# A change to a kernel

A Trainium2 kernel in Tile. Each change is traced through the code before it is run; then its result is given, and at the end why.

## The inputs

From the reference program:

~~~python
D_MODEL = 1024
BATCH = 1
SEQ = 512
DEPTH = 2
GRID_W = 64
CHUNK = 128
EPS = 1e-6
MIX_WIDTH = D_MODEL
RET_HEADS = 8
RET_DH = (MIX_WIDTH // 2) // RET_HEADS
RET_WIDTH = RET_HEADS * RET_DH
ROPE_BASE = 10000.0
NA_HEADS = 8
NA_DH = (MIX_WIDTH // 2) // NA_HEADS
NA_WIDTH = NA_HEADS * NA_DH
NA_WIN_R = 8
NA_WIN_C = 16
NA_QBLK = 16
AB_IN_DIM = 4 * RET_WIDTH + 3 * NA_WIDTH
SSD_INNER = 2 * D_MODEL
SSD_HEADDIM = 64
SSD_HEADS = SSD_INNER // SSD_HEADDIM
SSD_GROUPS = 4
SSD_HPG = SSD_HEADS // SSD_GROUPS
SSD_STATE = 128
SSD_CONV = 5
SSD_XBC = SSD_INNER + 2 * SSD_GROUPS * SSD_STATE
SSD_IN_DIM = SSD_INNER + SSD_XBC + 2 * SSD_HEADS
FFN_DIM = 2816
FFN_CONV = 3
N_EVEN = (DEPTH + 1) // 2
N_ODD = DEPTH // 2
CHUNK_2 = 64
N_MIXERS = 4
N_A = len(range(0, DEPTH, N_MIXERS))
N_B = len(range(1, DEPTH, N_MIXERS))
N_C = len(range(2, DEPTH, N_MIXERS))
N_D = len(range(3, DEPTH, N_MIXERS))
Q_BLOCK = 128
MLA_HEADS = 16
MLA_NOPE = 64
MLA_ROPE = 32
MLA_V = 64
def setup_inputs(seed=0):
    out = dict(first_inputs(seed))
    for name, value in second_inputs(seed + 1).items():
        if name != "x":
            out[name + "_2"] = value
    return out
def setup_inputs(seed=0):
    import zlib
    import numpy as np
    out = dict(_drawn_inputs(seed))
    spreads = {}
    factors = {'c_conv_b': 2.952,
     'norm_mix_2': 6.07,
     'norm_ffn_2': 3.682,
     'mla_q_norm_2': 8.0,
     'mla_kv_norm_2': 8.0,
     'mla_q_gain_2': 8.0,
     'mla_k_gain_2': 8.0,
     'mlstm_head_norm_2': 8.0}
    for name, (base, spread) in spreads.items():
        noise = np.random.default_rng([zlib.crc32(name.encode()), seed]).standard_normal(out[name].shape)
        drawn = base * np.exp(spread * noise) if base else spread * noise
        out[name] = __import__('jax').numpy.asarray(drawn.astype(out[name].dtype))
    for name, factor in factors.items():
        out[name] = (out[name] * factor).astype(out[name].dtype)
    return out
~~~

## The kernel

This version passes the check below. Parts that the changes do not touch are left out, as marked.

~~~python
from collections import deque
from contextlib import ExitStack
import numpy as np
import concourse.bacc as bacc
import concourse.bass as bass
import concourse.tile as tile
from concourse import mybir
from concourse.bass_utils import run_bass_kernel_spmd
F32 = mybir.dt.float32
F32R = mybir.dt.float32r
BF16 = mybir.dt.bfloat16
I32 = mybir.dt.int32
# ... lines 13 to 17 left out
P = 128
S = 512
D = 1024
KB = D // P
FF = 2816
FB = FF // P
# ... lines 24 to 26 left out
SLOT = 516
NSLOT = 78
def _layout(items):
    at, off = {}, 0
    for name, width in items:
        at[name] = (off, off + width)
# ... lines 33 to 103 left out
def pack(i):
# ... lines 105 to 110 left out
    na = np.concatenate([2048 + 512 * j + 128 * p + np.arange(128) for p in range(4) for j in range(3)])
# ... lines 112 to 149 left out
    a["w_if"] = _packT(i["mlstm_w_if_2"][0], np.tile(np.arange(8), 16))
# ... lines 151 to 158 left out
    for n, g in enumerate(gs):
# ... lines 160 to 169 left out
    put("qn", _cols(i["mla_q_norm_2"][0]))
# ... lines 171 to 181 left out
def weave(main, fill, ratio=1.0):
    tm = tf = 0.0
    live = True
    for c in main:
        tm += c
        while live and tf < tm * ratio:
            try:
                tf += next(fill)
            except StopIteration:
                live = False
        yield c
    if live:
        yield from fill
def chain(*gens):
    for g in gens:
        yield from g
def drain(*gens):
# ... lines 199 to 204 stand in the diff
        nc = self.nc
        def pool(name, bufs, **k):
            return ctx.enter_context(tc.tile_pool(name=name, bufs=bufs, **k))
        self.cp = pool("c", 1)
        self.wp = pool("w", 3)
        self.sp = pool("s", 1)
        self.mp = pool("m", 3)
        self.pp = pool("pp", 1, space=PSUM)
        self.dp = pool("dr", 1, space=DRAM)
        self.slots = deque(range(NSLOT))
        self.banks = deque(range(8))
        self.own = {}
        self.n = 0
        self.low = NSLOT
        self.prm = self.cp.tile([P, NPRM], F32, name="prm")
        self.cst = self.cp.tile([P, NCST], F32, name="cst")
        self.ones = self.cp.tile([P, P], F32, name="ones")
        self.idb = self.cp.tile([P, P], BF16, name="idb")
        self.mlab = self.cp.tile([P, P], BF16, name="mlab")
        self.mupb = self.cp.tile([P, P], BF16, name="mupb")
        self.mlowb = self.cp.tile([P, P], BF16, name="mlowb")
        self.sel = self.cp.tile([P, 64], F32R, name="sel")
# ... lines 227 to 229 left out
        nc.vector.tensor_copy(self.idb, self.c("id"))
# ... lines 231 to 233 left out
        nc.vector.tensor_add(self.sel, self.c("id")[:, 0:64], self.c("id")[:, 64:128])
    def p(self, name):
        s, e = PRM[name]
        return self.prm[:, s:e]
# ... lines 238 to 240 left out
    def T(self, *shape, dt=F32):
        shape = shape or (S,)
        i = self.slots.popleft()
        self.low = min(self.low, len(self.slots))
        self.n += 1
        full = self.sp.tile([P, SLOT], dt, tag=f"S{i}", name=f"v{self.n}")
        w = int(np.prod(shape))
        t = full[:, :w]
        if len(shape) == 2:
            t = t.rearrange("p (a b) -> p a b", b=shape[1])
        elif len(shape) == 3:
            t = t.rearrange("p (a b c) -> p a b c", b=shape[1], c=shape[2])
        self.own[id(t)] = (i, t)
        return t
    def R(self, *shape):
        return self.T(*shape, dt=F32R)
    def rel(self, *ts):
        for t in ts:
            if isinstance(t, (list, tuple)):
                self.rel(*t)
            else:
                self.slots.append(self.own.pop(id(t))[0])
    def bank(self):
        i = self.banks.popleft()
        self.n += 1
        t = self.pp.tile([P, S], F32, tag=f"B{i}", name=f"b{self.n}")
        self.own[id(t)] = (i, t)
        return t
    def brel(self, *ts):
        for t in ts:
            self.banks.append(self.own.pop(id(t))[0])
    def sm(self, tag, *shape, bufs=None):
        w = int(np.prod(shape))
        t = self.mp.tile([P, w], F32, tag=tag, name=f"{tag}_{self.n}", bufs=bufs)
        self.n += 1
        if len(shape) == 2:
            t = t.rearrange("p (a b) -> p a b", b=shape[1])
# ... lines 278 to 286 stand in the diff
        else:
# ... lines 288 to 294 stand in the diff
        self.nc.gpsimd.tensor_add(out, x, y)
    def wload(self, src):
        nc = self.nc
        w = src.shape[-1]
        self.n += 1
        raw = self.wp.tile([P, 1024], F32, tag="raw", name=f"wr{self.n}")[:, :w]
        hi = self.wp.tile([P, 1024], F32R, tag="whi", name=f"wh{self.n}")[:, :w]
        lo = self.wp.tile([P, 1024], F32R, tag="wlo", name=f"wl{self.n}")[:, :w]
        nc.sync.dma_start(out=raw, in_=src)
        nc.scalar.activation(hi, raw, AF.Copy)
        self.sub(lo, raw, hi.bitcast(F32))
        return hi, lo
    def mm3(self, ps, lh, ll, rh, rl, start, stop):
        mm = self.nc.tensor.matmul
# ... lines 309 to 314 stand in the diff
            ps = self.bank()
            parts = -(-kb // 8)
            k0 = 0
            for c in range(parts):
                kn = (kb - k0 + parts - c - 1) // (parts - c)
                wh, wl = self.wload(w[n][:, k0 * P:(k0 + kn) * P])
                for k in range(kn):
                    s = slice(k * P, (k + 1) * P)
                    kk = k0 + k
                    self.mm3(ps, wh[:, s], wl[:, s], xh[kk], xl[kk], kk == 0, kk == kb - 1)
                k0 += kn
                if c < parts - 1:
                    yield 0.648 * kn
            evac(n, ps)
            self.brel(ps)
            yield 0.648 * kn
    def gemm_N(self, w, kper, nc_, kb, X, evac, before=None, keep=False):
        xh, xl = X
        ps = [self.bank() for _ in range(4)]
        for ch in range(kb // kper):
            wh, wl = self.wload(w[ch])
            for kk in range(kper):
# ... lines 337 to 339 left out
                s = slice(kk * nc_, (kk + 1) * nc_)
                for tb in range(4):
                    t = slice(tb * P, (tb + 1) * P)
                    self.mm3(ps[tb][:, :nc_], xh[k][:, t], xl[k][:, t], wh[:, s], wl[:, s], k == 0, k == kb - 1)
            if ch == kb // kper - 1:
                evac(ps)
# ... lines 346 to 359 stand in the diff
        shape = list(out.shape)[1:]
        w = int(np.prod(shape))
        v, t = self.sm(f"nv{w}", *shape, bufs=2), self.sm(f"nt{w}", *shape, bufs=2)
        nc.vector.tensor_scalar(out=v, in0=src, scalar1=scale, scalar2=EPS, op0=ALU.mult, op1=ALU.add)
        nc.vector.tensor_scalar(out=t.bitcast(I32), in0=v.bitcast(I32), scalar1=1, scalar2=None,
                                op0=ALU.logical_shift_right)
        nc.vector.tensor_scalar(out=out.bitcast(I32), in0=t.bitcast(I32), scalar1=-1, scalar2=0x5F3759DF,
                                op0=ALU.mult, op1=ALU.add)
        for _ in range(3):
# ... lines 369 to 383 stand in the diff
    def bcast_sb(self, col):
        b = self.bcast(col)
        t = self.T()
# ... lines 387 to 405 stand in the diff
        u, s, s2, q = t
        nc.vector.scalar_tensor_tensor(out=u, in0=v, scalar=-1.0, in1=v, op0=ALU.mult, op1=ALU.min)
        nc.scalar.activation(u, u, AF.Exp)
        nc.vector.tensor_scalar_add(s, u, 2.0)
# ... lines 410 to 413 left out
        for k in (15, 13, 11, 9, 7, 5, 3):
            nc.vector.scalar_tensor_tensor(out=q, in0=q, scalar=1.0 / k, in1=s2, op0=ALU.add, op1=ALU.mult)
        nc.vector.scalar_tensor_tensor(out=q, in0=q, scalar=1.0, in1=s, op0=ALU.add, op1=ALU.mult)
        nc.vector.tensor_scalar(out=s, in0=v, scalar1=0.0, scalar2=0.5, op0=ALU.max, op1=ALU.mult)
# ... lines 418 to 449 stand in the diff
            self.brel(b)
    def spill(self, x, name):
        d = self.dp.tile([KB, P, S], F32, name=name)
        for k in range(KB):
# ... lines 454 to 456 left out
    def reload(self, xd):
        x = []
        for k in range(KB):
            t = self.T()
# ... lines 461 to 488 stand in the diff
            X[0].append(h)
            X[1].append(l)
            self.square(sqs, x[k], k)
        return f
    def mixer0(self, x, xd):
        nc = self.nc
        X, sqs = ([], []), []
        cs0, rampl, rampr = self.T(NCS0), self.T(384), self.T(384)
        held = []
        drain(self.gemm_N(self.a["w_rq"], 2, 512, KB, X, held.extend, self.first_rows(x, "g0", X, sqs), keep=True))
# ... lines 499 to 501 left out
        rc = self.rcol(sqs, D, "rc0")
        self.rel(sqs, x)
        rb = self.bcast_sb(rc)
        rc8 = self.sm("rc08", 4, bufs=1)
        nc.vector.tensor_scalar_mul(rc8, rc, 0.125)
# ... lines 507 to 514 left out
        def rot(nm, r):
            def f(ps):
                out = []
                for tb in range(4):
                    t = self.T(8, 2, 32)
                    nc.scalar.activation(t, ps[tb], AF.Copy, scale=r[:, tb:tb + 1])
                    cb = cos[:, tb:tb + 1, :].to_broadcast([P, 16, 32])
                    sb = sin[:, tb:tb + 1, :].to_broadcast([P, 8, 32])
                    o, s1 = self.T(8, 2, 32), self.T(8, 2, 32)
                    nc.vector.tensor_mul(o.rearrange("p a b c -> p (a b) c"), t.rearrange("p a b c -> p (a b) c"), cb)
                    nc.vector.tensor_mul(s1[:, :, 0, :], t[:, :, 1, :], sb)
                    nc.vector.tensor_mul(s1[:, :, 1, :], t[:, :, 0, :], sb)
                    nc.vector.tensor_sub(o[:, :, 0, :], o[:, :, 0, :], s1[:, :, 0, :])
                    nc.vector.tensor_add(o[:, :, 1, :], o[:, :, 1, :], s1[:, :, 1, :])
                    self.rel(t, s1)
                    out.append(o)
                nat[nm] = out
            return f
        V = {}
        def vev(ps):
            for tb in range(4):
# ... lines 536 to 543 left out
                for hf in range(2):
                    hi, lo = self.R(2, 3, 64), self.R(2, 3, 64)
                    src = vc[:, 4 * hf:4 * hf + 4, :].rearrange("p (q b) c -> p q b c", b=2)
# ... lines 547 to 554 left out
        def ret_pair(p):
# ... lines 556 to 567 left out
            Y = self.bank()
            first = True
            for hh in range(2):
# ... lines 571 to 580 left out
                for lb in range(4):
# ... lines 582 to 591 left out
                    wh, wl = self.R(), self.R()
# ... lines 593 to 604 left out
            sq, ys = self.T(), self.T()
# ... lines 606 to 618 left out
                nc.tensor.matmul(b[:, tb * P:(tb + 1) * P], re[:, tb].rearrange("p a b -> p (a b)"), self.c("id"),
                                 start=True, stop=True)
# ... lines 621 to 637 left out
        na = {}
        def naev(n, ps):
            p, j = divmod(n, 3)
            if j < 2:
# ... lines 642 to 647 left out
                hi, lo = self.R(), self.R()
# ... lines 649 to 653 left out
            else:
# ... lines 655 to 661 left out
                for hf in range(2):
                    b = self.bank()
                    src = w[hf].rearrange("p a b c -> p (a b c)")
                    for j in range(4):
                        nc.tensor.transpose(b[:, j * P:(j + 1) * P], src[:, j * P:(j + 1) * P], self.c("id"))
# ... lines 667 to 670 left out
        def na_pair(p):
            (qh, ql), (kh, kl), vn = na[p, 0], na[p, 1], na[p, 2]
            Ob = self.bank()
            for hf in range(2):
                for hh in range(2):
# ... lines 676 to 699 left out
                    b = self.bank()
# ... lines 701 to 707 left out
                    for j in range(2):
                        cb = 2 * hf + j
                        for kk in range(2):
                            nc.tensor.matmul(Ob[o, cb * P:(cb + 1) * P], vn[hf][:, 2 * j + kk, o], pt[:, 2 * j + kk],
                                             start=hf == 0 and j == 0 and kk == 0, stop=hf == 1 and j == 1 and kk == 1)
                    self.rel(pt)
                    yield 3.0
            self.rel(qh, ql, kh, kl, vn)
            hi, lo = self.R(), self.R()
            src = Ob.rearrange("p (b r c) -> p r b c", b=4, c=16)
            v4 = lambda t: t.rearrange("p (r b c) -> p r b c", b=4, c=16)
            nc.scalar.activation(v4(hi), src, AF.Copy)
            nc.vector.tensor_sub(v4(lo), src, v4(hi.bitcast(F32)))
            self.brel(Ob)
            O[4 + p] = (hi, lo)
            yield 1.0
        def nag(p):
            yield from self.gemm_T(self.a["w_na"], 3 * p, 3 * p + 3, KB, X, naev)
        rot("rq", rc)(held)
        self.brel(*held)
        drain(self.gemm_N(self.a["w_rk"], 2, 512, KB, X, rot("rk", rc8)),
              self.gemm_N(self.a["w_rv"], 2, 512, KB, X, vev))
        drain(weave(chain(ret_pair(0), ret_pair(1), ret_pair(2), ret_pair(3)),
                    chain(nag(0), nag(1)), 0.55))
        self.rel(list(V.values()), nat["rq"], nat["rk"], cs0, rampl, rampr)
        drain(weave(chain(na_pair(0), na_pair(1)), chain(nag(2), nag(3)), 1.2))
        drain(weave(chain(na_pair(2), na_pair(3)), self.gemm_T(self.a["w_rg"], 0, 4, KB, X, rgev), 0.8))
# ... lines 735 to 747 stand in the diff
        us = {}
        H = ([], [])
        def ev(n, ps):
            h, u = self.T(), self.T()
            q = prm[:, n]
            nc.vector.tensor_mul(h, ps, rb)
            nc.scalar.activation(u, h, AF.Identity, scale=q[:, 1:2], bias=q[:, 3:4])
            nc.vector.scalar_tensor_tensor(out=u[:, 1:], in0=h[:, :S - 1], scalar=q[:, 0:1], in1=u[:, 1:],
                                           op0=ALU.mult, op1=ALU.add)
            nc.vector.scalar_tensor_tensor(out=u[:, :S - 1], in0=h[:, 1:], scalar=q[:, 2:3], in1=u[:, :S - 1],
                                           op0=ALU.mult, op1=ALU.add)
            self.rel(h)
            us[n % 2] = u
            if n % 2:
                ge = self.T()
                nc.scalar.activation(ge, us[0], AF.Gelu_apprx_tanh)
                nc.vector.tensor_mul(ge, ge, us[1])
                hi, lo = self.split(ge)
                H[0].append(hi)
# ... lines 767 to 783 stand in the diff
        nat = {n: self.T(4, 64) for n in ("sl", "ecs", "tw", "dec")}
        hl = self.R()
        def dtev(n, ps):
            t = self.T()
            nc.vector.tensor_mul(t, ps, rb)
            nc.scalar.activation(t, t, AF.Identity, bias=self.p("dtb"))
            b = self.bank()
            for tb in range(4):
                nc.tensor.transpose(b[:, tb * P:(tb + 1) * P], t[:, tb * P:(tb + 1) * P], self.c("id"))
# ... lines 793 to 801 left out
            nc.vector.scalar_tensor_tensor(out=la, in0=d3, scalar=-1.0, in1=ea.unsqueeze(1).to_broadcast([P, 4, 64]),
                                           op0=ALU.mult, op1=ALU.mult)
            b = self.bank()
# ... lines 805 to 822 left out
            b = self.bank()
            for c in range(4):
                nc.tensor.transpose(b[:, c * P:(c + 1) * P], c2[:, c].rearrange("p a b -> p (a b)"), self.c("id"))
# ... lines 826 to 830 left out
        def xev(n, ps):
# ... lines 832 to 860 left out
                nc.tensor.transpose(b[:, c * P:(c + 1) * P], src(c), self.c("id"))
            return b
        Y = {}
        def scan(g):
# ... lines 865 to 891 left out
            xs, hs, H = {}, {}, [None, None]
# ... lines 893 to 935 left out
            W = {}
# ... lines 937 to 953 left out
            sqs = []
            yb = {}
            def intra(i):
# ... lines 957 to 971 left out
                y, y2, sq = self.T(), self.T(), self.T()
# ... lines 973 to 978 left out
                nc.scalar.activation(sq, y2, AF.Square)
                Y[g, pr] = self.split(y2, self.p("cng")[:, n:n + 1])
                self.rel(y2)
                if pr in (1, 2):
                    self.pool_add(sqs[0], sqs[0], sq)
                    self.rel(sq)
                else:
                    sqs.append(sq)
            weigh(0, 0)
            weigh(1, 0)
            yield 2.0
            for n in range(3):
                for d in range(2):
# ... lines 992 to 994 left out
                    yield 3.0
# ... lines 996 to 999 left out
            yield 2.0
# ... lines 1001 to 1003 left out
            yield 2.0
            decay(1)
            yield 3.0
            for i in range(8):
                if i + 2 < 8:
                    decay(i + 2)
                yield 1.5
                intra(i)
                yield 2.5
            self.rel(cb, xn, inter)
            rg = self.rcol(sqs, 512, f"rg{g}")
            self.rel(sqs)
            Y[g, "r"] = self.bcast_sb(rg)
# ... lines 1017 to 1062 stand in the diff
            self.nc.vector.tensor_add(t, x[n], ps)
            self.rel(x[n])
            x[n] = t
        return f
    def mla(self, x):
# ... lines 1068 to 1074 stand in the diff
        cq, ckv = ([], []), ([], [])
        kr = self.T(4, 32)
        ssr = self.sm("ssr", 4, bufs=1)
        def lat(nm, dst, gain):
            def f(n, ps):
                t = self.T()
                nc.scalar.activation(t, ps, AF.Square)
                sq[nm].append(t)
                h, l = self.split(ps, self.p(gain)[:, n:n + 1])
                dst[0].append(h)
                dst[1].append(l)
            return f
# ... lines 1087 to 1089 left out
        def krev(n, ps):
            t = self.T()
            nc.vector.tensor_mul(t, ps, rb)
            b = self.bank()
            for tb in range(4):
                nc.tensor.transpose(b[:, tb * P:(tb + 1) * P], t[:, tb * P:(tb + 1) * P], self.c("id"))
            self.rel(t)
            u, w, v = self.T(4, 32), self.T(4, 32), self.T(4, 32)
            nc.scalar.activation(u, b.rearrange("p (t h) -> p t h", h=P)[:, :, 0:32], AF.Copy)
            self.brel(b)
            nc.scalar.activation(w, u, AF.Square)
            nc.vector.tensor_reduce(out=ssr, in_=w, op=ALU.add, axis=AX.X)
            nc.vector.tensor_mul(u, u, kg.unsqueeze(1).to_broadcast([P, 4, 32]))
            nc.vector.tensor_mul(w[:, :, 0:16], u[:, :, 0:16], cos)
            nc.vector.tensor_mul(w[:, :, 16:32], u[:, :, 16:32], cos)
            nc.vector.tensor_mul(v[:, :, 0:16], u[:, :, 16:32], sin)
            nc.vector.tensor_mul(v[:, :, 16:32], u[:, :, 0:16], sin)
            nc.vector.tensor_sub(kr[:, :, 0:16], w[:, :, 0:16], v[:, :, 0:16])
            nc.vector.tensor_add(kr[:, :, 16:32], w[:, :, 16:32], v[:, :, 16:32])
            self.rel(u, v, w)
# ... lines 1110 to 1117 stand in the diff
            b, v = self.colsum(sq[nm])
            self.rel(sq[nm])
            nc.vector.tensor_mul(r, v[:, :, 0], r2)
            self.brel(b)
            self.rsqrt(r, r, 1.0 / dim)
            nc.vector.tensor_mul(r, r, rc)
            nc.vector.tensor_mul(rr, r, r)
        self.rel(X, rb)
        qg = self.p("qgain")
        tabs = self.T(4, 4, 16)
        for n, (t, g) in enumerate(((cos, 0), (cos, 1), (self.c("nsin2").rearrange("p (t c) -> p t c", c=16), 1), (sin, 0))):
            nc.gpsimd.tensor_mul(tabs[:, :, n], t, qg[:, 16 * g:16 * g + 16].unsqueeze(1).to_broadcast([P, 4, 16]))
        Q = {}
        def nat(w, nc_, kb, C):
            W = [self.wload(w[:, k * nc_:min(kb, k + 2) * nc_]) for k in range(0, kb, 2)]
            for tb in range(4):
                ps = self.bank()
                t = slice(tb * P, (tb + 1) * P)
                for k in range(kb):
                    wh, wl = W[k // 2]
                    s = slice(k % 2 * nc_, (k % 2 + 1) * nc_)
                    self.mm3(ps[:, :nc_], C[0][k][:, t], C[1][k][:, t], wh[:, s], wl[:, s], k == 0, k == kb - 1)
                yield tb, ps
                self.brel(ps)
        def proj(qd):
            ss = self.sm("qss", 4, 4, bufs=2)
            Q[qd, "q"] = []
            for tb, ps in nat(self.a["w_uq"][qd], 384, 3, cq):
# ... lines 1146 to 1148 left out
                nc.scalar.activation(s, pv, AF.Square)
# ... lines 1150 to 1157 left out
                Q[qd, "q"].append(o)
# ... lines 1159 to 1167 left out
            for tb, ps in nat(self.a["w_ukv"][qd], 512, 2, ckv):
# ... lines 1169 to 1175 left out
                hi, lo = self.R(2, 3, 64), self.R(2, 3, 64)
                nc.gpsimd.memset(hi[:, :, 1, :].bitcast(F32), 0.0)
                nc.gpsimd.memset(lo[:, :, 1, :].bitcast(F32), 0.0)
                src = ps[:, 256:512].rearrange("p (q b c) -> p q b c", b=2, c=64)
                r = rkv[:, tb:tb + 1]
                hs, ls = hi[:, :, 0:3:2, :], lo[:, :, 0:3:2, :]
# ... lines 1182 to 1201 left out
        def load(h):
            qd, hh = divmod(h, 4)
            qk = []
            for nm in ("q", "k"):
                b = self.bank()
                for tb in range(4):
                    nc.tensor.transpose(b[:96, tb * P:(tb + 1) * P], Q[qd, nm][tb][:, hh, :], self.c("id"))
                hi, lo = self.R(), self.R()
# ... lines 1210 to 1246 left out
                nc.tensor.transpose(b[:, qb * P:(qb + 1) * P], Pn[qb][:, kb * P:(kb + 1) * P], self.c("id"))
# ... lines 1248 to 1255 left out
        def value(h, kb):
# ... lines 1257 to 1265 left out
            if kb == 3:
                self.rel(hd[h][2])
                if hh == 1:
                    hi, lo = self.split(ob[pr])
# ... lines 1270 to 1274 left out
        def pre_o():
            for n in range(KB):
                ps = self.bank()
                wh, wl = self.wload(self.a["w_o2"][n][:, 0:6 * P])
# ... lines 1279 to 1283 left out
                yield 3.9
        def take(gen, n):
            for _ in range(n):
                next(gen, None)
        drain(proj(0))
# ... lines 1289 to 1291 left out
        for u in range(64 + LV + 1):
# ... lines 1293 to 1299 left out
            if u == 50:
                self.rel(cq, ckv, kr, tabs)
                x.clear()
                x.extend(self.reload(xd))
# ... lines 1304 to 1306 left out
            if u + 3 < 64 and (u + 3) % 4 == 0:
                if (u + 3) % 16 == 0:
                    drain(gens[(u + 3) // 16])
# ... lines 1310 to 1312 left out
        drain(fo)
        for n in range(KB):
            ps = self.bank()
            if n % 4 == 0:
                wh, wl = self.wload(self.a["w_o2b"][n // 4])
            for k in range(2):
                s = slice((2 * (n % 4) + k) * P, (2 * (n % 4) + k + 1) * P)
                self.mm3(ps, wh[:, s], wl[:, s], O[0][6 + k], O[1][6 + k], k == 0, k == 1)
            self.resid(x)(n, ps)
            self.brel(ps)
        self.rel(O)
        return x
# ... lines 1325 to 1331 stand in the diff
        for hf in range(2):
            H = ([], [])
            def ev(n, ps):
                t, h = self.T(), self.T()
                nc.scalar.activation(t, ps, AF.Relu)
                nc.vector.tensor_mul(h, t, t)
                hi, lo = self.split(h)
                H[0].append(hi)
                H[1].append(lo)
                self.rel(t, h)
            def ev2(n, ps):
                t, o = self.T(), self.T()
                nc.vector.tensor_mul(t, ps, rb)
                nc.vector.tensor_add(o, x[n], t)
                self.rel(x[n], t)
# ... lines 1347 to 1353 stand in the diff
            drain(self.gemm_T(w2, 0, KB, 16, H, ev2))
            self.rel(H)
        self.rel(rb)
        return x
# ... lines 1358 to 1364 stand in the diff
        def ifev(n, ps):
            t = self.T()
            nc.vector.tensor_mul(t, ps, rb)
            b15 = self.sm("b15", 1, bufs=1)
            nc.vector.tensor_scalar_mul(b15, self.p("bif"), 1.0 / 15)
            nc.scalar.activation(t, t, AF.Tanh, scale=1.0 / 15, bias=b15)
            b = self.bank()
            for tb in range(4):
                nc.tensor.transpose(b[:, tb * P:(tb + 1) * P], t[:, tb * P:(tb + 1) * P], self.c("id"))
# ... lines 1374 to 1381 left out
            b = self.bank()
# ... lines 1383 to 1393 left out
            b = self.bank()
            for c in range(4):
                nc.tensor.transpose(b[:, c * P:(c + 1) * P], rep[:, c].rearrange("p a b -> p (a b)"), self.c("id"))
            self.rel(rep)
            at, M = self.T(), self.T()
            nc.vector.tensor_copy(at, b)
            self.brel(b)
            nc.vector.tensor_tensor_scan(out=M, data0=at, data1=at, initial=0.0, op0=ALU.max, op1=ALU.max)
            self.rel(at)
            nc.scalar.activation(hl, M, AF.Copy)
            nc.vector.tensor_sub(hl[64:128, :], M[64:128, :], hl[64:128, :].bitcast(F32))
            b = self.bank()
            for c in range(4):
                nc.tensor.transpose(b[:, c * P:(c + 1) * P], M[:, c * P:(c + 1) * P], self.c("id"))
# ... lines 1408 to 1418 left out
        def mvev(cg):
            def f(ps):
                for tb in range(4):
                    hi, lo = self.R(2, 258), self.R(2, 258)
                    src = ps[tb].rearrange("p (a b) -> p a b", b=256)
                    r = rc[:, tb:tb + 1]
                    nc.gpsimd.memset(hi[:, :, 256:258].bitcast(F32), 1.0)
                    nc.gpsimd.memset(lo[:, :, 256:258].bitcast(F32), 0.0)
                    nc.scalar.activation(hi[:, :, 0:256], src, AF.Copy, scale=r)
                    nc.vector.scalar_tensor_tensor(out=lo[:, :, 0:256], in0=src, scalar=r,
                                                   in1=hi[:, :, 0:256].bitcast(F32), op0=ALU.mult, op1=ALU.subtract)
                    V[tb, cg] = (hi, lo)
# ... lines 1431 to 1438 left out
        def head(h):
# ... lines 1440 to 1442 left out
            M = self.T()
# ... lines 1444 to 1448 left out
            W = []
            for sb in range(4):
                s = slice(sb * P, (sb + 1) * P)
                n0 = min(sb * P, 256)
# ... lines 1453 to 1465 left out
                wh, wl = self.R(), self.R()
# ... lines 1467 to 1473 left out
            for tb in range(4):
                b = self.bank()
                t = slice(tb * P, (tb + 1) * P)
                for sb in range(tb + 1):
                    vh, vl = V[sb, h // 2]
                    self.mm3(b[:, :258], W[sb][0][:, t], W[sb][1][:, t], vh[:, h % 2], vl[:, h % 2],
# ... lines 1480 to 1487 left out
                nc.scalar.activation(v, u, AF.Square, accum_out=ss)
                self.rsqrt(ss, ss, 1.0 / 256)
                nc.vector.tensor_scalar_mul(u, u, ss)
                self.rel(v)
                fin.append(u)
                yield 1.5
            self.rel(W)
            for j in range(2):
                b = self.bank()
                for tb in range(4):
                    nc.tensor.transpose(b[:, tb * P:(tb + 1) * P], fin[tb][:, j * P:(j + 1) * P], self.c("id"))
                n = 2 * h + j
                t = self.T()
                nc.vector.scalar_tensor_tensor(out=t, in0=b, scalar=self.p("hn")[:, n:n + 1], in1=G[n],
                                               op0=ALU.mult, op1=ALU.mult)
                self.brel(b)
                hi, lo = self.split(t)
                self.rel(t, G[n])
                O[0].append(hi)
                O[1].append(lo)
                yield 1.5
# ... lines 1509 to 1511 left out
        def qkg(h):
            return self.gemm_T(self.a["w_mqk"], 2 * h, 2 * h + 2, KB, X, qkev)
        def og(h):
            return self.gemm_T(self.a["w_mo"], 2 * h, 2 * h + 2, KB, X, oev)
        def vg(c):
# ... lines 1517 to 1523 stand in the diff
        drain(head(3))
        self.rel(hl)
        drain(self.gemm_T(self.a["w_o3"], 0, KB, KB, O, self.resid(x)))
        self.rel(O)
        return x
def build(tc, a, stages=99):
    nc = tc.nc
    with ExitStack() as ctx:
# ... lines 1532 to 1534 left out
        for n in range(KB):
            t = k.T()
            nc.scalar.dma_start(out=t, in_=a["xT"][n])
            x.append(t)
# ... lines 1539 to 1551 left out
        if isinstance(stages, int):
# ... lines 1553 to 1555 left out
        for n, t in enumerate(x):
# ... lines 1557 to 1559 left out
def kernel(**inputs):
    arrays = pack(inputs)
    nc = bacc.Bacc("TRN2", target_bir_lowering=False, num_devices=1)
    aps = {n: nc.dram_tensor("in_" + n, v.shape, mybir.dt.from_np(v.dtype), kind="ExternalInput").ap()
# ... lines 1564 to 1569 left out
~~~

## The check

Each version is built for the chip and then run in the instruction-level simulator with its race detector on. The run must end, and the outputs must be finite and agree with the reference within bounds. A version can fail by a data race, a semaphore race, a deadlock, NaN or inf, wrong values, a read of memory that it has not written, or a refusal by the build. The simulator fills memory that was never written with NaN and refuses most reads of bytes that still belong to an earlier tile. Tile gives a tile its slot at its first write; tiles of one tag take their slots in the order in which the code first writes them, while other ready work may be reordered; a deadlock over slots is found when the kernel is built. The race detector takes semaphore waits and drains, with what follows from them, as order. Queue order serves between TensorE's matmuls and transposes, except in the row-tile case below; on another engine it does not order a compute instruction's write after an earlier compute instruction's read, whatever the distance. It also counts as data races, when nothing orders them, two engines on one PSUM bank and 32-partition quadrant, reads included; two matmuls from different row tiles of one tiling mode into one bank and quadrant; and two Pool instructions in which different Q7 cores both read or both write the same 16 partitions, the cores being counted from each operand's start partition. A wait on an engine's compute instruction covers its earlier compute instructions. Most reads of SBUF or PSUM bytes last written under another tensor's name are refused, padding included.

## Change 1, to the kernel above

~~~diff
--- before.py
+++ after.py
@@ -199,6 +199,58 @@
     for g in gens:
         for _ in g:
             pass
+class Post:
+    def __init__(self, net, st, g, xd, tag, tail, steps, done):
+        self.net, self.st, self.g, self.xd, self.tag = net, st, g, xd, tag
+        self.tail, self.steps, self.done = tail, steps, done
+        self.x = []
+        self.at = [0, 0]
+        self.rb = [None, None]
+    def stats(self, hf):
+        tbs = range(2 * hf, 2 * hf + 2)
+        self.rc = self.net.rcol(self.st["sq"], D, f"{self.tag}{hf}", tbs)
+    def rows(self, hf):
+        self.rb[hf] = self.net.bcast(self.rc, range(2 * hf, 2 * hf + 2))
+    def apply(self, hf, upto):
+        n = self.net
+        hs = slice(hf * S // 2, (hf + 1) * S // 2)
+        for k in range(self.at[hf], upto):
+            m, x = self.st["m"][k][:, hs], self.x[k][:, hs]
+            n.nc.vector.scalar_tensor_tensor(out=m, in0=m, scalar=n.p(self.g)[:, k:k + 1], in1=self.rb[hf][:, hs],
+                                             op0=ALU.mult, op1=ALU.mult)
+            n.nc.vector.tensor_add(x, x, m)
+            if k == KB - 1:
+                n.brel(self.rb[hf])
+            if hf:
+                n.rel(self.st["m"][k])
+        self.at[hf] = max(upto, self.at[hf])
+    def finish(self, firsts):
+        n = self.net
+        self.x.extend(n.reload(self.xd))
+        drain(self.tail(0))
+        W = []
+        for i, _ in enumerate(self.tail(1)):
+            if i in (0, 2, 4):
+                W.append(n.wload_s(firsts[i // 2]))
+            if i == self.steps[0]:
+                self.stats(0)
+            if i == self.steps[1]:
+                self.rows(0)
+                self.apply(0, 2)
+        self.done()
+        return W
+    def ready(self, hf, k):
+        if hf == 0:
+            self.apply(0, min(k + 2, KB))
+            if k == 2:
+                self.stats(1)
+                self.net.rel(self.st["sq"])
+            if k == 5:
+                self.rows(1)
+            if k == KB - 1:
+                self.apply(1, 1)
+        else:
+            self.apply(1, min(k + 2, KB))
 class Net:
     def __init__(self, ctx, tc, a):
         self.tc, self.nc, self.a = tc, tc.nc, a
@@ -278,9 +330,12 @@
         elif len(shape) == 3:
             t = t.rearrange("p (a b c) -> p a b c", b=shape[1], c=shape[2])
         return t
-    def split(self, src, scale=None, src2=None):
+    def split(self, src, scale=None):
+        hi, lo = self.R(), self.R()
+        self.split_to(hi, lo, src, scale)
+        return hi, lo
+    def split_to(self, hi, lo, src, scale=None):
         nc = self.nc
-        hi, lo = self.R(), self.R()
         if scale is None:
             nc.scalar.activation(hi, src, AF.Copy)
             nc.vector.tensor_sub(lo, src, hi.bitcast(F32))
@@ -288,7 +343,6 @@
             nc.scalar.activation(hi, src, AF.Copy, scale=scale)
             nc.vector.scalar_tensor_tensor(out=lo, in0=src, scalar=scale, in1=hi.bitcast(F32),
                                            op0=ALU.mult, op1=ALU.subtract)
-        return hi, lo
     def sub(self, out, x, y):
         self.nc.vector.tensor_sub(out, x, y)
     def pool_add(self, out, x, y):
@@ -309,6 +363,12 @@
         mm(ps, lh, rh, start=start, stop=False)
         mm(ps, lh, rl, start=False, stop=False)
         mm(ps, ll, rh, start=False, stop=stop)
+    def wload_s(self, src):
+        w = src.shape[-1]
+        self.n += 1
+        raw = self.wp.tile([P, 1024], F32, tag="raw", name=f"wr{self.n}")[:, :w]
+        self.nc.sync.dma_start(out=raw, in_=src)
+        return [self.split(raw[:, j:j + S]) for j in range(0, w, S)]
     def gemm_T(self, w, n0, n1, kb, X, evac):
         xh, xl = X
         for n in range(n0, n1):
@@ -346,14 +406,14 @@
                 if not keep:
                     self.brel(*ps)
             yield 2.592 * kper
-    def colsum(self, sqs, rhs=None):
+    def colsum(self, sqs, rhs=None, tbs=range(4)):
         b = self.bank()
         rhs = self.ones[:, 0:2] if rhs is None else rhs
         v = b[:, 0:8].rearrange("p (a b) -> p a b", b=2)
         for n, sq in enumerate(sqs):
-            for tb in range(4):
+            for tb in tbs:
                 self.nc.tensor.matmul(v[:, tb, :], sq[:, tb * P:(tb + 1) * P], rhs,
-                                      start=n == 0 and tb == 0, stop=n == len(sqs) - 1 and tb == 3)
+                                      start=n == 0 and tb == tbs[0], stop=n == len(sqs) - 1 and tb == tbs[-1])
         return b, v
     def rsqrt(self, out, src, scale):
         nc = self.nc
@@ -369,15 +429,16 @@
             nc.vector.tensor_mul(t, out, out)
             nc.vector.scalar_tensor_tensor(out=t, in0=t, scalar=-0.5, in1=v, op0=ALU.mult, op1=ALU.mult)
             nc.vector.scalar_tensor_tensor(out=out, in0=t, scalar=1.5, in1=out, op0=ALU.add, op1=ALU.mult)
-    def rcol(self, sqs, dim, tag):
-        b, v = self.colsum(sqs)
+    def rcol(self, sqs, dim, tag, tbs=range(4)):
+        b, v = self.colsum(sqs, None, tbs)
         r = self.sm(tag, 4, bufs=1)
-        self.rsqrt(r, v[:, :, 0], 1.0 / dim)
+        s = slice(tbs[0], tbs[-1] + 1)
+        self.rsqrt(r[:, s], v[:, s, 0], 1.0 / dim)
         self.brel(b)
         return r
-    def bcast(self, col):
+    def bcast(self, col, tbs=range(4)):
         b = self.bank()
-        for tb in range(4):
+        for tb in tbs:
             self.nc.tensor.matmul(b[:, tb * P:(tb + 1) * P], col[:, tb:tb + 1].to_broadcast([P, P]), self.c("id"),
                                   start=True, stop=True)
         return b
@@ -387,19 +448,6 @@
         self.nc.scalar.activation(t, b, AF.Copy)
         self.brel(b)
         return t
-    def sumsq(self, srcs):
-        acc = None
-        for s in srcs:
-            sq = self.T()
-            self.nc.scalar.activation(sq, s, AF.Square)
-            if acc is None:
-                acc = sq
-            else:
-                na = self.T()
-                self.pool_add(na, sq, acc)
-                self.rel(sq, acc)
-                acc = na
-        return acc
     def softplus(self, out, v, w):
         nc = self.nc
         t = [self.T(w) for _ in range(4)]
@@ -418,32 +466,53 @@
         nc.vector.tensor_add(q, q, s)
         nc.vector.tensor_scalar_mul(out, q, 2.0)
         self.rel(t)
-    def enter(self, xs, g, tag, firsts):
-        W = [self.wload(w) for w in firsts]
+    def enter(self, xs, g, tag, firsts, more):
+        X, sqs = ([], []), []
         ps = [self.bank() for _ in firsts]
-        X, x, sqs = ([], []), [], []
-        for k, xk in enumerate(xs):
-            x.append(xk)
-            h, l = self.split(xk, self.p(g)[:, k:k + 1])
-            X[0].append(h)
-            X[1].append(l)
-            s = slice(k * P, (k + 1) * P)
-            for (wh, wl), b in zip(W, ps):
-                self.mm3(b, wh[:, s], wl[:, s], h, l, k == 0, k == KB - 1)
-            self.square(sqs, xk, k)
-        rc = self.rcol(sqs, D, tag)
-        self.rel(sqs)
+        if isinstance(xs, list):
+            x, halves = xs, [slice(0, S)]
+            W = [self.wload_s(w) for w in firsts]
+            ready = None
+        else:
+            x, halves = xs.x, [slice(0, S // 2), slice(S // 2, S)]
+            W = xs.finish(firsts)
+            ready = xs.ready
+        for n, hs in enumerate(halves):
+            for k in range(KB):
+                if ready:
+                    ready(n, k)
+                if n == 0:
+                    X[0].append(self.R())
+                    X[1].append(self.R())
+                h, l = X[0][k][:, hs], X[1][k][:, hs]
+                self.split_to(h, l, x[k][:, hs], self.p(g)[:, k:k + 1])
+                for w, b in zip(W, ps):
+                    wh, wl = w[k // 4]
+                    s = slice(k % 4 * P, (k % 4 + 1) * P)
+                    self.mm3(b[:, hs], wh[:, s], wl[:, s], h, l, k == 0, k == KB - 1)
+                self.square(sqs, x[k][:, hs], k, hs)
+        self.rel(W)
+        for n, w in enumerate(more):
+            b = self.bank()
+            wh, wl = self.wload(w)
+            for k in range(KB):
+                s = slice(k * P, (k + 1) * P)
+                self.mm3(b, wh[:, s], wl[:, s], X[0][k], X[1][k], k == 0, k == KB - 1)
+            ps.append(b)
+            if n == 0:
+                rc = self.rcol(sqs, D, tag)
+                self.rel(sqs)
         return x, X, rc, ps
-    def square(self, sqs, src, n):
-        sq = self.T()
-        self.nc.scalar.activation(sq, src, AF.Square)
+    def square(self, sqs, src, n, hs=slice(0, S)):
         if n in (0, KB - 1):
-            sqs.append(sq)
+            if len(sqs) <= n // (KB - 1):
+                sqs.append(self.T())
+            self.nc.scalar.activation(sqs[n // (KB - 1)][:, hs], src, AF.Square)
         else:
-            na = self.T()
-            self.pool_add(na, sq, sqs[0])
-            self.rel(sq, sqs[0])
-            sqs[0] = na
+            sq = self.T()
+            self.nc.scalar.activation(sq[:, hs], src, AF.Square)
+            self.pool_add(sqs[0][:, hs], sq[:, hs], sqs[0][:, hs])
+            self.rel(sq)
     def flush(self, ps, evac):
         for n, b in enumerate(ps):
             evac(n, b)
@@ -461,28 +530,33 @@
             self.nc.sync.dma_start(out=t, in_=xd[k])
             x.append(t)
         return x
-    def postnorm(self, st, g, xd, tag):
-        nc = self.nc
-        x = self.reload(xd)
-        rc = self.rcol(st["sq"], D, tag)
-        self.rel(st["sq"])
-        rb = self.bcast(rc)
-        for k in range(KB):
-            t, o = self.T(), self.T()
-            nc.vector.scalar_tensor_tensor(out=t, in0=st["m"][k], scalar=self.p(g)[:, k:k + 1], in1=rb,
-                                           op0=ALU.mult, op1=ALU.mult)
-            nc.vector.tensor_add(o, x[k], t)
-            self.rel(x[k], t, st["m"][k])
-            if k == KB - 1:
-                self.brel(rb)
-            yield o
     def evac_m(self, st):
-        def f(n, ps):
-            self.square(st["sq"], ps, n)
-            m = self.T()
-            self.nc.vector.tensor_copy(m, ps)
-            st["m"].append(m)
+        def f(n, ps, hs=slice(0, S)):
+            self.square(st["sq"], ps[:, hs], n, hs)
+            if len(st["m"]) <= n:
+                st["m"].append(self.T())
+            self.nc.vector.tensor_copy(st["m"][n][:, hs], ps[:, hs])
         return f
+    def gemm_tail(self, w, n0, n1, kb, X, evac, free=None):
+        W = {}
+        xh, xl = X
+        def run(hf):
+            hs = slice(hf * S // 2, (hf + 1) * S // 2)
+            for n in range(n0, n1):
+                ps = self.bank()
+                for k in range(kb):
+                    if hf == 0 and k % 8 == 0:
+                        W[n, k // 8] = self.wload(w[n][:, k * P:min(k + 8, kb) * P])
+                    wh, wl = W[n, k // 8]
+                    s = slice(k % 8 * P, (k % 8 + 1) * P)
+                    self.mm3(ps[:, hs], wh[:, s], wl[:, s], xh[k][:, hs], xl[k][:, hs], k == 0, k == kb - 1)
+                    if k == kb - 1:
+                        evac(n, ps, hs)
+                        self.brel(ps)
+                        yield 0.324
+                    else:
+                        yield 0.324
+        return run
     def first_rows(self, x, g, X, sqs):
         def f(k):
             h, l = self.split(x[k], self.p(g)[:, k:k + 1])
@@ -735,13 +809,13 @@
         self.rel(X, rb)
         st = {"m": [], "sq": []}
         Xo = ([o[0] for o in O], [o[1] for o in O])
-        drain(self.gemm_T(self.a["w_o0"], 0, KB, KB, Xo, self.evac_m(st)))
-        self.rel(Xo)
-        return self.postnorm(st, "g1", xd, "rp0")
+        drain(self.gemm_T(self.a["w_o0"], 0, 5, KB, Xo, self.evac_m(st)))
+        tail = self.gemm_tail(self.a["w_o0"], 5, KB, KB, Xo, self.evac_m(st))
+        return Post(self, st, "g1", xd, "rp0", tail, (5, 16), lambda: self.rel(Xo))
     def ffn(self, x, l):
         nc = self.nc
         wu = self.a[f"w_up{l}"]
-        x, X, rc, ps = self.enter(x, f"g{4 * l + 2}", f"rcf{l}", [wu[0], wu[1], wu[2]])
+        x, X, rc, ps = self.enter(x, f"g{4 * l + 2}", f"rcf{l}", [wu[0], wu[1], wu[2]], [wu[3], wu[4]])
         xd = self.spill(x, f"xf{l}")
         rb = self.bcast_sb(rc)
         prm = self.p(f"ffn{l}").rearrange("p (n c) -> p n c", c=4)
@@ -767,17 +841,17 @@
                 H[1].append(lo)
                 self.rel(us[0], us[1], ge)
         self.flush(ps, ev)
-        drain(self.gemm_T(wu, 3, 2 * FB, KB, X, ev))
+        drain(self.gemm_T(wu, 5, 2 * FB, KB, X, ev))
         self.rel(X, rb)
         st = {"m": [], "sq": []}
-        drain(self.gemm_T(self.a[f"w_dn{l}"], 0, KB, FB, H, self.evac_m(st)))
-        self.rel(H)
-        return self.postnorm(st, f"g{4 * l + 3}", xd, f"rpf{l}")
+        drain(self.gemm_T(self.a[f"w_dn{l}"], 0, KB - 1, FB, H, self.evac_m(st)))
+        tail = self.gemm_tail(self.a[f"w_dn{l}"], KB - 1, KB, FB, H, self.evac_m(st))
+        return Post(self, st, f"g{4 * l + 3}", xd, f"rpf{l}", tail, (4, 15), lambda: self.rel(H))
     def ssd(self, x):
         nc = self.nc
         RS, RS3 = 0.7, 0.6
         wx = self.a["w_xbc"]
-        x, X, rc, ps = self.enter(x, "g4", "rc1", [self.a["w_dt"][0], wx[0], wx[1]])
+        x, X, rc, ps = self.enter(x, "g4", "rc1", [self.a["w_dt"][0], wx[0], wx[1]], [wx[2], wx[3]])
         xd = self.spill(x, "xs")
         rb = self.bcast_sb(rc)
         conv = self.p("conv").rearrange("p (n c) -> p n c", c=6)
@@ -1017,46 +1091,56 @@
             yield 1.0
         m = [None] * 8
         st = {"m": [], "sq": []}
-        def oproj(g):
-            for n2 in range(4):
-                wh, wl = self.wload(self.a["w_co"][g, n2])
-                for j in range(2):
-                    n = 2 * n2 + j
-                    ps = self.bank()
-                    for k in range(4):
-                        s = slice((4 * j + k) * P, (4 * j + k + 1) * P)
-                        self.mm3(ps, wh[:, s], wl[:, s], Y[g, k][0], Y[g, k][1], k == 0, k == 3)
-                    t = self.T()
-                    nc.vector.tensor_mul(t, ps, Y[g, "r"])
-                    self.brel(ps)
-                    if m[n] is None:
-                        m[n] = t
-                    else:
-                        t2 = self.T()
-                        nc.vector.tensor_add(t2, t, m[n])
-                        self.rel(t, m[n])
-                        m[n] = t2
-                    if g == 3:
-                        self.square(st["sq"], m[n], n)
-                        st["m"].append(m[n])
-                    yield 2.6
+        full = slice(0, S)
+        def omm(g, n, w, hs):
+            ps = self.bank()
+            for k in range(4):
+                s = slice((4 * (n % 2) + k) * P, (4 * (n % 2) + k + 1) * P)
+                self.mm3(ps[:, hs], w[0][:, s], w[1][:, s], Y[g, k][0][:, hs], Y[g, k][1][:, hs], k == 0, k == 3)
+            t = self.T()
+            nc.vector.tensor_mul(t[:, hs], ps[:, hs], Y[g, "r"][:, hs])
+            self.brel(ps)
+            if g == 0:
+                m[n] = t
+                return
+            nc.vector.tensor_add(m[n][:, hs], t[:, hs], m[n][:, hs])
+            self.rel(t)
+            if g == 3:
+                self.square(st["sq"], m[n][:, hs], n, hs)
+        def oproj(g, n1=KB):
+            for n in range(n1):
+                if n % 2 == 0:
+                    w = self.wload(self.a["w_co"][g, n // 2])
+                omm(g, n, w, full)
+                yield 2.6
+            if n1 == KB:
+                orel(g)
+        def orel(g):
             for k in range(4):
                 self.rel(Y[g, k])
             self.rel(Y[g, "r"])
+        W = {}
+        def tail(hf):
+            for n in range(2, KB):
+                if hf == 0 and n % 2 == 0:
+                    W[n // 2] = self.wload(self.a["w_co"][3, n // 2])
+                omm(3, n, W[n // 2], slice(hf * S // 2, (hf + 1) * S // 2))
+                yield 1.3
         def xbc(g):
             yield from self.gemm_T(self.a["w_xbc"], 6 * g, 6 * g + 6, KB, X, xev)
         def zg(g):
             yield from self.gemm_T(self.a["w_z"], 4 * g, 4 * g + 4, KB, X, zev)
         self.flush(ps, lambda n, b: dtev(n, b) if n == 0 else xev(n - 1, b))
-        drain(self.gemm_T(wx, 2, 6, KB, X, xev))
+        drain(self.gemm_T(wx, 4, 6, KB, X, xev))
         drain(weave(scan(0), chain(zg(0), xbc(1)), RS))
         drain(weave(scan(1), chain(zg(1), oproj(0), xbc(2)), RS))
         drain(weave(scan(2), chain(zg(2), xbc(3), zg(3)), RS))
         self.rel(X, rb)
         drain(weave(scan(3), chain(oproj(1), oproj(2)), RS3))
-        drain(oproj(3))
+        drain(oproj(3, 2))
         self.rel(list(nat.values()), hl)
-        return self.postnorm(st, "g5", xd, "rp1")
+        st["m"] = m
+        return Post(self, st, "g5", xd, "rp1", tail, (1, 4), lambda: orel(3))
     def resid(self, x):
         def f(n, ps):
             t = self.T()
@@ -1068,7 +1152,8 @@
         nc = self.nc
         LT, LV = 6, 7
         wk = self.a["w_dkv"]
-        x, X, rc, ps = self.enter(x, "g8", "rc2", [wk[0], wk[1], wk[2]])
+        x, X, rc, ps = self.enter(x, "g8", "rc2", [wk[0], wk[1], wk[2]],
+                                  [self.a["w_dq"][0], self.a["w_dq"][1]])
         xd = self.spill(x, "xm")
         rb = self.bcast_sb(rc)
         sq = {"q": [], "kv": []}
@@ -1110,8 +1195,9 @@
         rq, rkv = self.sm("rcq", 4, bufs=1), self.sm("rckv", 4, bufs=1)
         rq2, rkv2 = self.sm("rcq2", 4, bufs=1), self.sm("rckv2", 4, bufs=1)
         latkv = lat("kv", ckv, "kvn")
-        self.flush(ps, lambda n, b: latkv(n, b) if n < 2 else krev(n, b))
-        drain(self.gemm_T(self.a["w_dq"], 0, 3, KB, X, lat("q", cq, "qn")))
+        latq = lat("q", cq, "qn")
+        self.flush(ps, lambda n, b: latkv(n, b) if n < 2 else krev(n, b) if n == 2 else latq(n - 3, b))
+        drain(self.gemm_T(self.a["w_dq"], 2, 3, KB, X, latq))
         r2 = self.sm("rc2s", 4, bufs=1)
         nc.vector.tensor_mul(r2, rc, rc)
         for nm, r, rr, dim in (("kv", rkv, rkv2, 256), ("q", rq, rq2, 384)):
@@ -1325,7 +1411,7 @@
     def mlp(self, x, l):
         nc = self.nc
         w1 = self.a[f"w_f1{l}"]
-        x, X, rc, ps = self.enter(x, f"g{9 + 2 * l}", f"rcm{l}", [w1[0], w1[1], w1[2]])
+        x, X, rc, ps = self.enter(x, f"g{9 + 2 * l}", f"rcm{l}", [w1[0], w1[1], w1[2]], [w1[3], w1[4]])
         r2 = self.sm(f"rcm2{l}", 4, bufs=1)
         nc.vector.tensor_mul(r2, rc, rc)
         rb = self.bcast_sb(r2)
@@ -1347,7 +1433,7 @@
                 x[n] = o
             if hf == 0:
                 self.flush(ps, ev)
-            drain(self.gemm_T(w1, 16 if hf else 3, 16 * hf + 16, KB, X, ev))
+            drain(self.gemm_T(w1, 16 if hf else 5, 16 * hf + 16, KB, X, ev))
             if hf:
                 self.rel(X)
             w2 = self.a[f"w_f2{l}"][:, :, 2048 * hf:2048 * (hf + 1)]
@@ -1358,7 +1444,7 @@
     def mlstm(self, x):
         nc = self.nc
         wq = self.a["w_mqk"]
-        x, X, rc, ps = self.enter(x, "g10", "rc3", [self.a["w_if"][0], wq[0], wq[1]])
+        x, X, rc, ps = self.enter(x, "g10", "rc3", [self.a["w_if"][0], wq[0], wq[1]], [wq[2], wq[3]])
         rb = self.bcast_sb(rc)
         gn = {n: self.sm("gt" + n, 4, 4, bufs=1) for n in ("a", "em")}
         hl = self.R()
@@ -1517,7 +1603,7 @@
             return self.gemm_N(self.a["w_mv"][c], 2, 512, KB, X, mvev(c))
         self.flush(ps, lambda n, b: ifev(n, b) if n == 0 else qkev(n - 1, b))
         drain(vg(0))
-        drain(weave(head(0), chain(og(0), qkg(1)), 1.2))
+        drain(weave(head(0), chain(og(0)), 1.2))
         drain(weave(head(1), chain(og(1), qkg(2), vg(1)), 2.0))
         drain(weave(head(2), chain(og(2), qkg(3), og(3)), 1.5))
         self.rel(X, rb)
~~~

### Trace

1. Hunks in order.
- `Post`: new class that finishes a residual in two 256-column halves. It touches `st["m"]`, `st["sq"]`, reloaded `x`, two `rb` banks and tags `{tag}0`, `{tag}1`.
- `split` now calls `split_to` and drops `src2`.
- `wload_s`: the `raw` tag plus four S slots per 1024-wide weight.
- `colsum`, `rcol`, `bcast`: gain `tbs`.
- `sumsq` and `postnorm` go.
- `enter`: two halves, slot-resident weights `W`, and `more` weights.
- `square`: in-place sum, halves.
- `evac_m`: halves. `gemm_tail`: weights kept across halves.
- `mixer0`, `ffn`, `ssd`: return `Post`. `ssd` gets `omm`, `oproj`, `tail`.
- `mla`, `mlp`, `mlstm`: two more first products; later ranges start later.

2. Does `finish` hit every step index? For `w_o0`, `gemm_tail(…, 5, KB, KB…)` yields 3×8 = 24 times per half, and steps are (5, 16). For `w_dn`, one n with kb 22 gives 22 yields, and steps are (4, 15). For ssd, n = 2..7 gives 6 yields, i = 0..5, and steps are (1, 4). Loads at i = 0, 2, 4 all occur, so `W` has three entries each time.

3. Weight slots: can the tail hold more than three `whi`/`wlo`? The pool is `pool("w", 3)`. Mixer0 loads n = 5, 6, 7 (three). Ffn loads k = 0, 8, 16 (widths 1024, 1024, 768: three). Ssd loads at n = 2, 4, 6 (three). All are used again in half 1, so no fourth `whi` may be first written before that. Inside the window the only loads are `wload_s`, which writes `raw` and S slots, not `whi`. Each `raw` is read only by its own conversion. The next `self.wload(w)` comes in the `more` loop, after `tail(1)` is drained. No slot cycle forms.

4. S slots against `NSLOT = 78`, of the `Post` finishes worst at ffn's. H is 22 pairs = 44; `st["m"]` 8; `sq` 2; reloaded x 8: 62. `W` adds 3 firsts × 2 chunks × 2 = 12: 74. The tail handles only n = 7, and `square` for n = 7 uses `sqs[1]`, with no temporary. `apply(0, 2)` allocates nothing. Then `self.done()` frees 44 and X takes 16. So 74 of 78, provided no earlier stage leaves more than four slots held; unseen lines of the earlier stages cannot be checked there. Mixer0 needs 16+8+2+8+12 = 46, plus one temporary.

5. Banks, 8. `enter` takes 3, the tail 1, `stats(0)` one briefly, `rows(0)` one: at most 6. During `ready`, 3 plus rb[0], the short `stats(1)` bank and then rb[1] make 5. `apply` frees each at k = 7. `more` brings `ps` to 5, with one more for `rcol`. In the flushes 3 banks remain; `dtev` and `ifev` reassign one name `b` after use. Their inner releases are partly left out, as are those of `xev` and `qkev`; the printed part stays within 3.

6. Does `apply` run each k once per half? Finish: at[0] = 2. ready(0,0): upto 2, nothing. ready(0,1): k = 2. ready(0,6): k = 7, rb[0] freed. ready(0,7): upto 8, nothing; then `apply(1, 1)` does k = 0. ready(1,0): k = 1; ready(1,6): k = 7, rb[1] freed. Each x[k] half is updated before `split_to` reads it. `n.rel(self.st["m"][k])` falls in half 1 after its last read. `rows(1)` at k = 5 precedes the first `apply(1, …)`.

7. Is any unwritten half read? `stats(0)` uses tbs 0, 1 and reads sq columns 0:256. After `tail(0)`, `sqs[0]` holds n 0..6 there and `sqs[1]` holds n = 7. `stats(1)` at ready(0,2) comes after `tail(1)`, reading 256:512, and only then is `st["sq"]` released. `rcol` writes `r[:, s]`, two columns; `rows(hf)` reads just those two, from `self.rc` of the same half (`rows(0)` precedes `stats(1)`). `rsqrt` gets shape [2], so tags nv2/nt2, bufs 2. The bank's read `v[:, s, 0]` covers exactly the summed columns. `apply(0)` reads `rb[:, 0:256]`, which `bcast` wrote.

8. Do two halves in one PSUM bank destroy each other? In `enter`, half 1 begins with k == 0, `start` set, on `b[:, hs]`. The Trainium skill's PSUM page says that flag clears bits over the whole 2 KiB bank, not data. Half 0 ended at k = 7 before half 1's first matmul, so its sums only rest there; half 1 overwrites, then adds on its own columns. Partial `colsum` sets `start` only at n == 0 and tb == tbs[0]; the second column finds its bit clear and overwrites, then sums. `gemm_tail` uses a fresh bank per half, and reads only `ps[:, hs]`.

9. In-place sums: `self.pool_add(sqs[0][:, hs], sq[:, hs], sqs[0][:, hs])`. All operands are SBUF, start at partition 0, with equal patterns, so each Q7 core keeps its own 16 partitions. This is legal for GpSimd, which the skill bars from PSUM. ACT writes the first value and Tile orders it. DVE's in-place `m` and `x` updates use identical input and output patterns. `scalar_tensor_tensor` takes m from SBUF and rb from PSUM, so only one PSUM tensor input.

10. Weight indexing in `enter`: `w[k // 4]`, slice `k % 4`; `wload_s` cuts at j = 0, 512, so k = 5 gives chunk 1, columns 128:256, equal to columns 640:768 of the raw weight. `self.rel(W)` recurses lists and tuples down to the objects from `R()`, whose ids are in `own`.

11. Ssd: `omm` at g = 0 sets m[n]; later groups add in place. `oproj(3, 2)` does n = 0, 1; the tail does 2..7 with `W[n // 2]` and `n % 2` matching the earlier 2-per-load layout. Y[3] is held until `orel(3)` in `done`. `st["m"] = m` passes the full list, and squares begin at n = 0, so `sqs[0]` exists.

12. Ranges. Ffn: flush n 0..4, then gemm from 5; us parity continues. Mlp: 5. Ssd: n−1 = 0..3, then 4..6. Mla: kv 0, 1, kr 2, then `latq(0)`, `latq(1)`, then w_dq 2. Mlstm: wq[2], wq[3] replace `qkg(1)`, which covered 2..4; they are ready before head(1). Nothing is doubled or dropped.

13. Removed names: no printed line calls `sumsq`, `postnorm` or `split` with `src2`; left-out lines cannot be searched. `build` ends on `mlp`/`mlstm`, which return lists, by the printed returns; its stage dispatch is left out.

14. The new sm tags are a few tiny tiles (four extra r columns, nv2/nt2), so growth is small; the total cannot be formed.

15. Weighing: no printed line gives a fault. The riskiest new access is the tail's reuse of kept `whi`/`wlo` through half 1 with three buffers, closed by `wload_s` using only `raw` and S slots. The next is the 74 slots at ffn's finish, closed by `NSLOT = 78`. A pass is forecast, with residual risk in unseen releases.

Verdict before the run: it passes the check (chance of passing: 85 in 100).

### Result

The version passed the check.

## Why change 1 passed

A near version read memory that it had not written, or went out of bounds:

~~~text
RuntimeError: Attempt to read data for sbuf tensor v647_3108 (id: 590) accessed memory that's potentially conflicting with
  - v434_2010 (line 298, 
~~~

From that version to this one:

~~~diff
--- before.py
+++ after.py
@@ -508,5 +508,5 @@
             if len(sqs) <= n // (KB - 1):
                 sqs.append(self.T())
-            self.nc.scalar.activation(sqs[-1][:, hs], src, AF.Square)
+            self.nc.scalar.activation(sqs[n // (KB - 1)][:, hs], src, AF.Square)
         else:
             sq = self.T()
~~~

The easiest place to break is the squares' sum across two halves in `enter`. In half 0, `square` at k = 0 appends `sqs[0]` and at k = 7 appends `sqs[1]`, each written in columns 0:256 only. In half 1, at k = 0, the test `len(sqs) <= n // (KB - 1)` is 2 <= 0, so nothing is appended. `sqs[n // (KB - 1)][:, hs]` then selects `sqs[0]` and writes its columns 256:512, which the `pool_add` at k = 1 reads.

In the near version `sqs[-1]` selects `sqs[1]` there. Columns 256:512 of `sqs[0]` are not yet written under that tile's name when k = 1 adds onto them. S slots are reused, so those bytes still belong to an earlier tile. The message fits: a read of `v647_3108` conflicts with `v434_2010`. It does not name the instruction; the likely reader is that `pool_add`, in the first `enter` given a `Post`.

When all columns come in one pass, `sqs[-1]` is correct, because the tile just appended is the last. The deciding rule, that most reads of bytes still held by another tile are refused, is the stated check, and the message shows it. The index comes from the code.

On a chip. No chip run of this version is shown, and a pass in the simulator leaves that open.

The trace in hindsight. The forecast was right, but no step ran `square` through half 1. Step 9 has only "ACT writes the first value" and step 7 checks only the `Post` sums, so the deciding index stayed untested.

Step 12: "4..6" should be 4 and 5, and `qkg(1)` covered 2 and 3, not "2..4". Step 14: "four extra r columns" is too few; each extra tag alone is 4 wide, and three `Post` sites are printed. Step 5: "with one more for `rcol`" on 5 is false; `rcol` runs at n == 0, with 4 held, so the peak is 5.

Steps 4, 5 and 13 rested partly on left-out lines. The pass settles the doubts over slots, banks and removed names.

To carry over. When a full-width pass is split into column halves that share a list of accumulators, run the second half's first trip by hand and check that each index picks the tile whose columns are read next, since a "last appended" index is sure to be right only in the first half.
